# Earlier, tile-by-tile refill of weight slot 9 over the residual tiles, and a new place in the DMA order for the last row-scale store

A Trainium2 kernel in raw Bass, reviewed for correctness before it was run.

## The reference

~~~python
import math
import jax, jax.numpy as jnp
from jax import lax
import numpy as np
D_MODEL = 1024
BATCH = 1
SEQ = 512
DEPTH = 1
DEC_BATCH = 8
DEC_SEQ = 1
PAST_LEN = 4096
PAGE_SIZE = 128
D_MIX = D_MODEL
D_SSM = D_MIX // 2
D_GMLP = D_MIX - D_SSM
SSM_GROUP = 16
N_SSM_GROUPS = D_SSM // SSM_GROUP
SSM_STATE = 64
CHUNK = 128
N_GMLP_HEADS = 4
GMLP_HEAD = D_GMLP // N_GMLP_HEADS
N_EXPERT_GROUPS = 4
EXPERTS_PER_GROUP = 8
N_EXPERTS = N_EXPERT_GROUPS * EXPERTS_PER_GROUP
TOP_K_INNER = 2
D_EXPERT = D_MODEL // 2
D_IN = 2 * D_SSM + 2 * D_GMLP
EPS = 1e-6
DT_MIN = 1e-3
DT_MAX = 1e-1
kernel_name = 'hymba_s5_gmlp_hmoe_step'
def _rmsnorm(x, g):
    xf = x.astype(jnp.float32)
    y = xf * lax.rsqrt(jnp.mean(xf * xf, axis=-1, keepdims=True) + EPS) * g.astype(jnp.float32)
    return y.astype(x.dtype)
def _cplx_affine_combine(e1, e2):
    a1r, a1i, b1r, b1i = e1
    a2r, a2i, b2r, b2i = e2
    ar = a2r * a1r - a2i * a1i
    ai = a2r * a1i + a2i * a1r
    br = a2r * b1r - a2i * b1i + b2r
    bi = a2r * b1i + a2i * b1r + b2i
    return (ar, ai, br, bi)
def _ssm(xa, h0_re, h0_im, lam_re, lam_im, log_dt, b_re, b_im, c_re, c_im, d_skip):
    f32 = jnp.float32
    lam_re = lam_re.astype(f32)
    lam_im = lam_im.astype(f32)
    dt = jnp.exp(log_dt.astype(f32))[:, None]
    mag = jnp.exp(lam_re * dt)
    ang = lam_im * dt
    lb_re = mag * jnp.cos(ang)
    lb_im = mag * jnp.sin(ang)
    den = lam_re * lam_re + lam_im * lam_im
    nr = lb_re - 1.0
    ni = lb_im
    k_re = (nr * lam_re + ni * lam_im) / den
    k_im = (ni * lam_re - nr * lam_im) / den
    b_re = b_re.astype(f32)
    b_im = b_im.astype(f32)
    bb_re = k_re[:, :, None] * b_re - k_im[:, :, None] * b_im
    bb_im = k_re[:, :, None] * b_im + k_im[:, :, None] * b_re
    bu_re = jnp.einsum('nlgh,gph->nlgp', xa, bb_re)
    bu_im = jnp.einsum('nlgh,gph->nlgp', xa, bb_im)
    h0_re = h0_re.astype(f32)
    h0_im = h0_im.astype(f32)
    bu_re = bu_re.at[:, 0].add(lb_re * h0_re - lb_im * h0_im)
    bu_im = bu_im.at[:, 0].add(lb_re * h0_im + lb_im * h0_re)
    a_re = jnp.broadcast_to(lb_re, bu_re.shape)
    a_im = jnp.broadcast_to(lb_im, bu_im.shape)
    _, _, h_re, h_im = lax.associative_scan(_cplx_affine_combine, (a_re, a_im, bu_re, bu_im), axis=1)
    y = (jnp.einsum('nlgp,ghp->nlgh', h_re, c_re.astype(f32))
         - jnp.einsum('nlgp,ghp->nlgh', h_im, c_im.astype(f32))
         + d_skip.astype(f32) * xa)
    return y, h_re[:, -1], h_im[:, -1]
def _spatial_gate(v, w_s, b_s):
    n, l = v.shape[0], v.shape[1]
    n_chunks = -(-l // CHUNK)
    pad = n_chunks * CHUNK - l
    vp = jnp.pad(v, ((0, 0), (0, pad), (0, 0), (0, 0)))
    vp = vp.reshape(n, n_chunks, CHUNK, N_GMLP_HEADS, GMLP_HEAD)
    mask = jnp.tril(jnp.ones((CHUNK, CHUNK), dtype=bool))
    w = jnp.where(mask[None], w_s, jnp.zeros_like(w_s)).astype(v.dtype)
    s = jnp.einsum('hij,ncjhd->ncihd', w, vp) + jnp.transpose(b_s).astype(v.dtype)[None, None, :, :, None]
    return s.reshape(n, n_chunks * CHUNK, N_GMLP_HEADS, GMLP_HEAD)[:, :l]
def _moe(h, p):
    f32 = jnp.float32
    n, l, d = h.shape
    t = h.reshape(n * l, d)
    gl = (t @ p['w_router_group']).astype(f32) + p['b_router_group'].astype(f32)
    pg = jax.nn.softmax(gl, axis=-1)
    gi = jnp.argmax(gl, axis=-1)
    p_top = jnp.take_along_axis(pg, gi[:, None], axis=1)
    el = ((t @ p['w_router_expert']).astype(f32) + p['b_router_expert'].astype(f32))
    el = el.reshape(-1, N_EXPERT_GROUPS, EXPERTS_PER_GROUP)
    el_sel = jnp.take_along_axis(el, gi[:, None, None], axis=1)[:, 0]
    pe = jax.nn.softmax(el_sel, axis=-1)
    wv, wi = lax.top_k(pe, TOP_K_INNER)
    wv = wv / jnp.sum(wv, axis=-1, keepdims=True) * p_top
    eidx = gi[:, None] * EXPERTS_PER_GROUP + wi
    combine = jnp.einsum('tk,tke->te', wv, jax.nn.one_hot(eidx, N_EXPERTS, dtype=f32)).astype(t.dtype)
    out = jnp.zeros_like(t)
    for e in range(N_EXPERTS):
        a = t @ p['w_gate'][e]
        u = t @ p['w_up'][e]
        out = out + combine[:, e:e + 1] * ((jax.nn.silu(a) * u) @ p['w_down'][e])
    return out.reshape(n, l, d)
def _layer(x, h0_re, h0_im, p):
    n, l = x.shape[0], x.shape[1]
    dt = x.dtype
    hn = _rmsnorm(x, p['norm1_g'])
    z = hn @ p['w_in']
    xa, ga, ub, vb = jnp.split(z, [D_SSM, 2 * D_SSM, 2 * D_SSM + D_GMLP], axis=-1)
    xa_f = xa.astype(jnp.float32).reshape(n, l, N_SSM_GROUPS, SSM_GROUP)
    y_a, h_re, h_im = _ssm(xa_f, h0_re, h0_im, p['lam_re'], p['lam_im'], p['log_dt'],
                           p['ssm_b_re'], p['ssm_b_im'], p['ssm_c_re'], p['ssm_c_im'], p['ssm_d'])
    y_a = (jax.nn.gelu(y_a.reshape(n, l, D_SSM), approximate=False)
           * jax.nn.sigmoid(ga.astype(jnp.float32))).astype(dt)
    ub = jax.nn.gelu(ub, approximate=False)
    vb = jax.nn.gelu(vb, approximate=False).reshape(n, l, N_GMLP_HEADS, GMLP_HEAD)
    vb = _rmsnorm(vb, p['gmlp_norm_g'])
    s = _spatial_gate(vb, p['gmlp_w_s'], p['gmlp_b_s'])
    y_b = ub * s.reshape(n, l, D_GMLP)
    mix = jnp.concatenate([_rmsnorm(y_a, p['out_norm_ssm_g']), _rmsnorm(y_b, p['out_norm_gmlp_g'])], axis=-1)
    x = x + mix @ p['w_out']
    x = x + _moe(_rmsnorm(x, p['norm2_g']), p)
    return x, h_re, h_im, vb.reshape(n, l, D_GMLP)
def setup_inputs(seed: int = 0) -> dict:
    key = jax.random.key(seed)
    ks = jax.random.split(key, 32)
    f32 = jnp.float32
    nrm = lambda k, shape, scale: jax.random.normal(k, shape, f32) * scale
    n_idx = jnp.arange(SSM_STATE, dtype=f32)
    inp = {}
    inp['x_prompt'] = nrm(ks[0], (BATCH, SEQ, D_MODEL), 1.0)
    inp['x_sample'] = nrm(ks[1], (DEC_BATCH, DEC_SEQ, D_MODEL), 1.0)
    inp['state_ssm_re'] = nrm(ks[2], (DEPTH, DEC_BATCH, N_SSM_GROUPS, SSM_STATE), 0.5)
    inp['state_ssm_im'] = nrm(ks[3], (DEPTH, DEC_BATCH, N_SSM_GROUPS, SSM_STATE), 0.5)
    inp['norm1_g'] = 1.0 + nrm(ks[4], (DEPTH, D_MODEL), 0.01)
    inp['w_in'] = nrm(ks[5], (DEPTH, D_MODEL, D_IN), D_MODEL ** -0.5)
    inp['lam_re'] = -0.5 + nrm(ks[6], (DEPTH, N_SSM_GROUPS, SSM_STATE), 0.01)
    inp['lam_im'] = math.pi * n_idx + nrm(ks[7], (DEPTH, N_SSM_GROUPS, SSM_STATE), 0.01)
    inp['log_dt'] = jax.random.uniform(ks[8], (DEPTH, N_SSM_GROUPS), f32, math.log(DT_MIN), math.log(DT_MAX))
    inp['ssm_b_re'] = nrm(ks[9], (DEPTH, N_SSM_GROUPS, SSM_STATE, SSM_GROUP), (2 * SSM_GROUP) ** -0.5)
    inp['ssm_b_im'] = nrm(ks[10], (DEPTH, N_SSM_GROUPS, SSM_STATE, SSM_GROUP), (2 * SSM_GROUP) ** -0.5)
    inp['ssm_c_re'] = nrm(ks[11], (DEPTH, N_SSM_GROUPS, SSM_GROUP, SSM_STATE), (2 * SSM_STATE) ** -0.5)
    inp['ssm_c_im'] = nrm(ks[12], (DEPTH, N_SSM_GROUPS, SSM_GROUP, SSM_STATE), (2 * SSM_STATE) ** -0.5)
    inp['ssm_d'] = nrm(ks[13], (DEPTH, N_SSM_GROUPS, SSM_GROUP), 1.0)
    inp['gmlp_norm_g'] = 1.0 + nrm(ks[14], (DEPTH, N_GMLP_HEADS, GMLP_HEAD), 0.01)
    inp['gmlp_w_s'] = nrm(ks[15], (DEPTH, N_GMLP_HEADS, CHUNK, CHUNK), CHUNK ** -0.5)
    inp['gmlp_b_s'] = 1.0 + nrm(ks[16], (DEPTH, N_GMLP_HEADS, CHUNK), 0.1)
    inp['out_norm_ssm_g'] = 1.0 + nrm(ks[17], (DEPTH, D_SSM), 0.01)
    inp['out_norm_gmlp_g'] = 1.0 + nrm(ks[18], (DEPTH, D_GMLP), 0.01)
    inp['w_out'] = nrm(ks[19], (DEPTH, D_MIX, D_MODEL), D_MIX ** -0.5)
    inp['norm2_g'] = 1.0 + nrm(ks[20], (DEPTH, D_MODEL), 0.01)
    inp['w_router_group'] = nrm(ks[21], (DEPTH, D_MODEL, N_EXPERT_GROUPS), D_MODEL ** -0.5)
    inp['b_router_group'] = nrm(ks[22], (DEPTH, N_EXPERT_GROUPS), 0.01)
    inp['w_router_expert'] = nrm(ks[23], (DEPTH, D_MODEL, N_EXPERTS), D_MODEL ** -0.5)
    inp['b_router_expert'] = nrm(ks[24], (DEPTH, N_EXPERTS), 0.01)
    inp['w_gate'] = nrm(ks[25], (DEPTH, N_EXPERTS, D_MODEL, D_EXPERT), D_MODEL ** -0.5)
    inp['w_up'] = nrm(ks[26], (DEPTH, N_EXPERTS, D_MODEL, D_EXPERT), D_MODEL ** -0.5)
    inp['w_down'] = nrm(ks[27], (DEPTH, N_EXPERTS, D_EXPERT, D_MODEL), D_EXPERT ** -0.5)
    inp['final_norm_g'] = 1.0 + nrm(ks[28], (D_MODEL,), 0.01)
    return inp
def reference(x_prompt, x_sample, state_ssm_re, state_ssm_im, norm1_g, w_in, lam_re, lam_im, log_dt,
              ssm_b_re, ssm_b_im, ssm_c_re, ssm_c_im, ssm_d, gmlp_norm_g, gmlp_w_s, gmlp_b_s,
              out_norm_ssm_g, out_norm_gmlp_g, w_out, norm2_g, w_router_group, b_router_group,
              w_router_expert, b_router_expert, w_gate, w_up, w_down, final_norm_g):
    sdt = state_ssm_re.dtype
    xp = x_prompt
    xs = x_sample
    re_p, im_p, re_s, im_s, v_s = [], [], [], [], []
    zeros_state = jnp.zeros((x_prompt.shape[0], N_SSM_GROUPS, SSM_STATE), jnp.float32)
    for i in range(DEPTH):
        p = dict(norm1_g=norm1_g[i], w_in=w_in[i], lam_re=lam_re[i], lam_im=lam_im[i], log_dt=log_dt[i],
                 ssm_b_re=ssm_b_re[i], ssm_b_im=ssm_b_im[i], ssm_c_re=ssm_c_re[i], ssm_c_im=ssm_c_im[i],
                 ssm_d=ssm_d[i], gmlp_norm_g=gmlp_norm_g[i], gmlp_w_s=gmlp_w_s[i], gmlp_b_s=gmlp_b_s[i],
                 out_norm_ssm_g=out_norm_ssm_g[i], out_norm_gmlp_g=out_norm_gmlp_g[i], w_out=w_out[i],
                 norm2_g=norm2_g[i], w_router_group=w_router_group[i], b_router_group=b_router_group[i],
                 w_router_expert=w_router_expert[i], b_router_expert=b_router_expert[i],
                 w_gate=w_gate[i], w_up=w_up[i], w_down=w_down[i])
        xp, hr_p, hi_p, _ = _layer(xp, zeros_state, zeros_state, p)
        xs, hr_s, hi_s, vrows = _layer(xs, state_ssm_re[i], state_ssm_im[i], p)
        re_p.append(hr_p.astype(sdt))
        im_p.append(hi_p.astype(sdt))
        re_s.append(hr_s.astype(sdt))
        im_s.append(hi_s.astype(sdt))
        v_s.append(vrows)
    y_prompt = _rmsnorm(xp, final_norm_g)
    y_sample = _rmsnorm(xs, final_norm_g)
    return (y_prompt, y_sample, jnp.stack(re_p), jnp.stack(im_p), jnp.stack(re_s), jnp.stack(im_s), jnp.stack(v_s))
_drawn_inputs = setup_inputs
def setup_inputs(seed=0):
    import zlib
    import numpy as np
    out = dict(_drawn_inputs(seed))
    spreads = {}
    factors = {'norm1_g': 4.18,
     'lam_re': 4.241,
     'gmlp_norm_g': 5.839,
     'out_norm_ssm_g': 6.797,
     'out_norm_gmlp_g': 6.647,
     'norm2_g': 3.692,
     'b_router_group': 4.774,
     'b_router_expert': 5.1,
     'final_norm_g': 5.466}
    for name, (base, spread) in spreads.items():
        noise = np.random.default_rng([zlib.crc32(name.encode()), seed]).standard_normal(out[name].shape)
        drawn = base * np.exp(spread * noise) if base else spread * noise
        out[name] = __import__('jax').numpy.asarray(drawn.astype(out[name].dtype))
    for name, factor in factors.items():
        out[name] = (out[name] * factor).astype(out[name].dtype)
    return out
~~~

## The kernel before

This version passed the check below.

Parts that the change does not touch are left out, as marked.

~~~python
import itertools
import math
from contextlib import ExitStack
import concourse.bass as bass
from concourse import mybir
D = 1024
DS = 512
NP_, NS = 512, 8
NTOK = NP_ + NS
NT = 5
ROWS = [128, 128, 128, 128, NS]
KD = D // 128
NQ, NST = 16, 128
T = 4
NB = NP_ // T
UC = NB + 2 * NS
YC = NB + NS
HC = YC + 1
HALF = NTOK // 2
NH = 4
NG, EPG, NE = 4, 8, 32
DE = 512
C = 64
NX = 2 * NTOK // C
NSLOT, UNIT = 10, 4096
FRONT_SLOTS = 6
ARENA = FRONT_SLOTS * UNIT
EPS = 1e-6
EMPTY = 2048
ROW = DE + 4
TWO_PI = 2.0 * math.pi
TWO_PI_IN, PI_IN = 6.283185, 3.1415925
MAGIC = 12582912.0
# ... lines 34 to 36 left out
BIG = 1e38
def build(nc, a, o):
    f32, i32, bf16 = mybir.dt.float32, mybir.dt.int32, mybir.dt.bfloat16
    ALU, ACT, AX = mybir.AluOpType, mybir.ActivationFunctionType, mybir.AxisListType
    ctx = ExitStack()
    with ctx:
        def sb(name, shape, dt=f32):
            return ctx.enter_context(nc.sbuf_tensor(name, shape, dt))
        def sem(name):
            return ctx.enter_context(nc.semaphore(name))
        x2_d = nc.dram_tensor("x2_d", (2 * NTOK, ROW), f32, kind="Internal").ap()
        y2_d = nc.dram_tensor("y2_d", (2 * NTOK, D), f32, kind="Internal").ap()
        mem = sb("mem", [128, ARENA + 24928])
        ring = mem[:, 0:NSLOT * UNIT].rearrange("p (s n) -> p s n", n=UNIT)
        front_c = sb("front_c", [128, 3072])
        def cut(at, *shape):
# ... lines 53 to 66 left out
        QT = at_word(0, NQ, 2, 160)
        MT = at_word(5120, NQ, 128)
        U = at_word(7168, NQ, UC)
        H = at_word(9472, 2, NQ, HC)
# ... lines 71 to 80 left out
        CT = at_word(17440, 2, NQ, 16)
        xTg = at_word(17952, KD, NTOK)
        PT = at_word(17952, NQ, 2, NST)
# ... lines 84 to 86 left out
        rot = at_word(32768, 2, NQ, NB)
        junk = [at_word(41984 + D * t if t < 4 else 32768, D) for t in range(NT)]
        diag = at_word(33792, NT, 128)
        z4 = at_word(13856, 4, DS)[0:NS]
# ... lines 91 to 97 left out
        WT = at_word(47176, NH, 128)
# ... lines 99 to 122 left out
        gfb = view(18432, D)
        xg = view(19456, 2, ROW)
        xgT = view(21504, 2, KD, C)
        hT = view(22528, 2, 4, C)
        yst = cut(0, 2, DE)
        y_kept = cut(1024, D)
        gated = cut(2048, 2, DE)
        sg, hh = gated, gated
        yin = ring[:, 6:9, :].rearrange("p s (c n) -> p (s c) n", n=D)
        ident = sb("ident", [128, 128])
        tiny = sb("tiny", [128, 96])
# ... lines 134 to 148 left out
        LG = early(0, NT, 36)
# ... lines 150 to 171 left out
        brb = small(336, 36)
        xxg = view(17408, ROW)
        xyst = xxg[:, 0:DE]
        xhT = view(23040, 4, C)
        xxgT = view(23296, KD, C)
        xsg = view(23296, DE)
        xhh = xsg
        xprod = view(17408, 2 * NT, NE)
# ... lines 180 to 195 left out
        tokens = cut(1024, NTOK)[64:128]
        x2_root = tiny[:, 0:20].rearrange("p (t w) -> p t w", w=4)
        of_last = small(1016, 2, NT, 2, 2)
        cw3 = as_bf16(small(1056, NT * 2 * 4)).rearrange("p (t j e w) -> p t j e w", t=NT, j=2, e=2)
        tok_cw = tiny[64:128, 92:96]
        psA = ctx.enter_context(nc.psum_tensor("psA", [128, 4, 512], f32))
        psB = ctx.enter_context(nc.psum_tensor("psB", [128, 4, 512], f32))
# ... lines 203 to 212 left out
            sem, "vb_ps vbp_ps vb_ev z4_rdy vbs_sum".split())
        ptst_rdy, qt_rdy, turn_rdy, rot_rdy = map(sem, "ptst_rdy qt_rdy turn_rdy rot_rdy".split())
        xa_ps, ua_copied, ub_copied, pt_ps, pt_copied, m_ps, m_copied, v_ps, v_used = map(
            sem, "xa_ps ua_copied ub_copied pt_ps pt_copied m_ps m_copied v_ps v_used".split())
        ga_ps, sig_ev, gr, vbn, dec_rdy, dec_used, h_rdy, h0_rdy, hout_rdy = map(
            sem, "ga_ps sig_ev gr vbn dec_rdy dec_used h_rdy h0_rdy hout_rdy".split())
        s_ps, s_ev, ub_ps, u_ev, yb_rdy, sqb_rdy, sumb_ps, rtb_rdy, mixb_rdy = map(
            sem, "s_ps s_ev ub_ps u_ev yb_rdy sqb_rdy sumb_ps rtb_rdy mixb_rdy".split())
        y_ps, y_ev, ya_rdy, sqa_rdy, suma_ps, rta_rdy, mixa_rdy = map(
            sem, "y_ps y_ev ya_rdy sqa_rdy suma_ps rta_rdy mixa_rdy".split())
        o_ps, o_ev, o_sc = sem("o_ps"), sem("o_ev"), sem("o_sc")
        wo_used = sem("wo_used")
        n2sq, n2rt, rest_in, x2T_ps, x2T_ev, lg_ps, lg_ev, wr_rdy, rt_rdy = map(
            sem, "n2sq n2rt rest_in x2T_ps x2T_ev lg_ps lg_ev wr_rdy rt_rdy".split())
        ex_in, ex_out, oh_rdy, pre_ps, tot_ps, slot_rdy, tbl_ps, tbl_rdy = map(
            sem, "ex_in ex_out oh_rdy pre_ps tot_ps slot_rdy tbl_ps tbl_rdy".split())
        iota_rdy, vals_rdy, xslot_rdy, xtbl_ps, xtbl_rdy = map(
            sem, "iota_rdy vals_rdy xslot_rdy xtbl_ps xtbl_rdy".split())
        gu_half, ig_rdy, is_rdy, gu_part = map(sem, "gu_half ig_rdy is_rdy gu_part".split())
        xx_ig, xx_in, xx_T, xx_Tev, xx_gu, xx_sg, xx_h, xx_hT, xx_hTev, xx_dn, xx_y, xx_out = map(
            sem, ("xx_ig xx_in xx_T xx_Tev xx_gu xx_sg xx_h xx_hT xx_hTev xx_dn xx_y xx_out").split())
        xg_in = [sem(f"xg_in{u}") for u in range(2)]
        y_out = [sem(f"y_out{u}") for u in range(2)]
        xgT_ps, xgT_ev, gu_ps, sg_rdy, h_done, hT_ps, hT_ev, dn_ps, y_cp = map(
            sem, "xgT_ps xgT_ev gu_ps sg_rdy h_done hT_ps hT_ev dn_ps y_cp".split())
        y_in = [sem(f"y_in{t}") for t in range(NT)]
        x2_out, root_out, zero_out, tokens_rdy, cw3_rdy, cw_ps, picks_rdy, rest_out, y_last = map(
            sem, "x2_out root_out zero_out tokens_rdy cw3_rdy cw_ps picks_rdy rest_out y_last".split())
        f_acc, f_ps, f_sum, f_sq, f_rt, f_done, f_out = map(sem, "f_acc f_ps f_sum f_sq f_rt f_done f_out".split())
        block = ctx.enter_context(nc.Block())
        w_gu = a["w_gu"]
        w_dn = a["w_down"]
        ORDER = (0, 4, 1, 2, 3)
        LAST_ORDER = (0, 1, 4, 2, 3)
        LAST_PS = [psA[:, 0:2, :], psA[:, 2:4, :], psB[:, 0:2, :], psA[:, 0:2, :], psB[0:NS, 2:4, :]]
        IN_PSUM = (0, 1)
        PRIOR = {6: 2, 7: 3 + 3, 9: 3}
        PIECES = {0: ((0, 1), (1, 2), (2, 4)), 1: ((0, 2), (2, 4))}
        UNITS = [(0, 0), (0, 1)]
        for e in range(1, NE - 2):
            UNITS += [(e, 0), (e, 1), (e - 1, 2)]
        UNITS += [(NE - 3, 2)] + [(e, j) for e in range(NE - 2, NE) for j in range(3)]
        def place_of(e, j):
            q = UNITS.index((e, j))
            before = PRIOR.get(q % NSLOT, 0) + (len(PIECES.get(q % NSLOT, (0,))) - 1 if q >= NSLOT else 0)
            return q % NSLOT, (q // NSLOT + 1 + before) * 16
        X_ROWS = [3, 2]
        IN_GROUP = [0, 1, 2, 2, 3, 3, 3, 3]
        def as8(s):
            return ring[:, s, :].rearrange("p (k n) -> p k n", k=KD)
        def as4(s):
            return ring[:, s, :].rearrange("p (k n) -> p k n", k=4)
        def by_pair(ps):
            return ps[:, :, :].rearrange("p a (b c) -> p (a b) c", c=256)
        def xsrc(t):
            return (a["x_prompt"][0, t * 128:(t + 1) * 128, :] if t < 4
                    else a["x_sample"].rearrange("b l d -> (b l) d"))
        def u_copy(ql, e, half):
            ps = (psA, psB)[half]
            src = ps[32 * ql:32 * ql + 32, :, 0:256].rearrange("p (m h) (b j) -> p j m h b", h=2, j=T)[:, 3 - e]
            dst = U[32 * e:32 * e + 32, :, NS:NS + NB].rearrange("p (x l) (h b) -> p l x h b", l=4, h=2)[:, ql, 2 * half:2 * half + 2]
            return dst, src
        U_SAMPLE = {3: 0, 0: NS + NB}
        def u_sample(ql, e, half):
            at, ps = U_SAMPLE[e], (psA, psB)[half]
            src = ps[32 * ql:32 * ql + 32, :, 256:256 + NS].rearrange("p (m h) n -> p h m n", h=2)[:, 1]
            dst = U[32 * e:32 * e + 32, :, at:at + NS].rearrange("p (x l) n -> p l x n", l=4)[:, ql, 2 * half:2 * half + 2]
            return dst, src
        own = {0: psA[:, 2:4, :], 1: psB[:, 0:2, :], 2: psB[:, 2:4, :], 3: psA[:, 2:4, :], 4: psA[:, 0:2, :]}
        def x2_rows(t):
            return x2_d[256 * t:256 * t + 2 * ROWS[t], :].rearrange("(p h) n -> p h n", h=2)
        def stored(eng, n, u):
            if not isinstance(n, int) or n > 0:
                eng.wait_ge(y_out[u], n * 16)
        @block.sync
        def _(sp):
            def unit(s, src):
                sp.dma_start(src[0], src[1]).then_inc(w_full[s], 16)
            for k in range(KD):
                sp.dma_start(xTg[:, k, :], a["x_T"][k]).then_inc(in_k[IN_GROUP[k]], 16)
                sp.dma_start(as8(6)[:, k, :], a["w_vb"][k]).then_inc(in_k[IN_GROUP[k]], 16)
            for t in range(NT):
                sp.dma_start(x2[0:ROWS[t], t, :], xsrc(t)).then_inc(x_in[t // 3], 16)
            unit(7, (ring[:, 7, :], a["w_xa"]))
            sp.wait_ge(vbp_ps, 1)
            unit(6, (ring[:, 6, :], a["w_ga"]))
            sp.wait_ge(xa_ps, 4)
            unit(7, (ring[:, 7, :], a["w_ub"]))
            sp.wait_ge(ga_ps, 4)
            unit(6, (ring[:, 6, :], a["w_out"][1]))
            sp.wait_ge(vbn, NT)
            sp.dma_start(o[6].rearrange("o b l n -> (o b l) n"), vbs[0:NS]).then_inc(st_out, 16)
            sp.wait_ge(hout_rdy, 1)
            for r in range(2):
                sp.dma_start(o[2 + r], hfin[:, r]).then_inc(st_out, 16)
                sp.dma_start(o[4 + r], hnew[:, r]).then_inc(st_out, 16)
            sp.wait_ge(consts, 5)
            sp.dma_start(y2_d[0:1024, :].rearrange("(a p) n -> p a n", p=128), zeros.unsqueeze(1).to_broadcast([128, 8, D])).then_inc(zero_out, 16)
            sp.dma_start(y2_d[1024:2 * NTOK, :], zeros[0:2 * NTOK - 1024]).then_inc(zero_out, 16)
            sp.wait_ge(ub_ps, 4)
            unit(7, (ring[:, 7, :], a["w_out"][0]))
            def load(q):
                e, j = UNITS[q]
                s = q % NSLOT
                unit(s, (ring[:, s, :], w_dn[e] if j == 2 else w_gu[2 * e + j]))
            def load_by_blocks(q):
                e, j = UNITS[q]
                s = q % NSLOT
                for k in range(4):
                    block = slice(2 * DE * k, 2 * DE * k + 2 * DE)
                    unit(s, (ring[:, s, block], (w_dn[e] if j == 2 else w_gu[2 * e + j])[:, block]))
            def store_x2(n):
                t = ORDER[n]
                sp.wait_ge(o_ev, n + 1)
                sp.dma_start(x2_rows(t)[:, :, 0:DE], x2[0:ROWS[t], t, :].rearrange("p (h n) -> p h n", h=2)).then_inc(x2_out, 16)
            sp.wait_ge(s_ev, NH)
            sp.dma_start(g2, a["norm2_g"]).then_inc(rest_in, 16)
            sp.dma_start(brb[:, 0:NG], a["b_router_group"].to_broadcast([128, NG])).then_inc(rest_in, 16)
            sp.dma_start(brb[:, NG:], a["b_router_expert"].to_broadcast([128, NE])).then_inc(rest_in, 16)
            sp.wait_ge(mixb_rdy, 4)
            sp.dma_start(wr, a["w_router"]).then_inc(rest_in, 16)
            sp.wait_ge(y_ps, 4)
            for q in range(3):
                load(q)
            sp.wait_ge(ya_rdy, 1)
            for q in (3, 4, 5, 8):
                load(q)
            for n in range(NT - 1):
                store_x2(n)
            sp.wait_ge(wo_used, 1)
            load(6)
            sp.wait_ge(o_ev, NT)
            sp.dma_start(x2_rows(3)[:, 0, 0:DE], x2[:, 3, 0:DE]).then_inc(x2_out, 16)
            sp.wait_ge(o_ps, NT + 1)
            load_by_blocks(7)
            sp.wait_ge(x2_out, 16 * (NT + 1))
            sp.wait_ge(n2sq, NT + 1)
            load_by_blocks(9)
            def load_piece(q, n):
                e, j = UNITS[q]
                s = q % NSLOT
                k0, k1 = PIECES[s][n]
                sp.dma_start(ring[:, s, 2 * DE * k0:2 * DE * k1],
                             (w_dn[e] if j == 2 else w_gu[2 * e + j])[:, 2 * DE * k0:2 * DE * k1]).then_inc(w_full[s], 16)
            sp.wait_ge(gu_part, 1)
            load_piece(NSLOT, 0)
            sp.wait_ge(gu_part, 2)
            load_piece(NSLOT, 1)
            sp.wait_ge(gu_half, 1)
            load_piece(NSLOT, 2)
            sp.wait_ge(gu_part, 3)
            load_piece(NSLOT + 1, 0)
            sp.wait_ge(gu_ps, 1)
            load_piece(NSLOT + 1, 1)
            for q in range(NSLOT + 2, 3 * NE):
                e_old, j_old = UNITS[q - NSLOT]
                if j_old == 0:
                    sp.wait_ge(gu_half, e_old + 1)
                elif j_old == 1:
                    sp.wait_ge(gu_ps, e_old + 1)
                else:
                    sp.wait_ge(dn_ps, e_old + 1)
                load(q)
            sp.dma_start(gfb, a["final_norm_g"].unsqueeze(0).to_broadcast([128, D])).then_inc(rest_in, 16)
            sp.wait_ge(gu_ps, NE - 2)
            sp.wait_ge(dn_ps, NE - 2)
            def residual(t):
                sp.dma_start(x2[0:ROWS[t], t, :].rearrange("p (h n) -> p h n", h=2), x2_rows(t)[:, :, 0:DE]).then_inc(y_in[t], 16)
            for t in LAST_ORDER[0:3]:
                residual(t)
            sp.wait_ge(rest_out, 1)
            for u in range(2):
                sp.wait_ge(y_out[u], 16 * (NE // 2 - 1))
            for n, t in enumerate(LAST_ORDER):
# ... lines 387 to 391 left out
            for n, t in enumerate(LAST_ORDER):
                sp.wait_ge(f_done, n + 1)
                dst = o[0][0, t * 128:(t + 1) * 128, :] if t < 4 else o[1].rearrange("b l d -> (b l) d")
                sp.dma_start(dst, x2[0:ROWS[t], t, :]).then_inc(f_out, 16)
            sp.wait_ge(f_out, 16 * NT)
        @block.scalar
        def _(act):
            A = nc.scalar.activation
# ... lines 400 to 439 left out
            def squares(t):
                v = vb[:, t, :] if t < 4 else vbs[0:NS]
                for h in range(NH):
                    A(vsq[:, t, 128 * h:128 * h + 128] if t < 4 else vsq_s[h][0:NS], v[:, 128 * h:128 * h + 128], ACT.Square,
                      accum_out=st[0:ROWS[t], 24 + 4 * t + h:25 + 4 * t + h])
            act.wait_ge(vb_ev, 4)
# ... lines 446 to 523 left out
            def square(n, t):
                r = ROWS[t]
                act.wait_ge(o_ev, n + 1)
                A(squared[n % 2][0:r], x2[0:r, t, :], ACT.Square, accum_out=ss[0:r, 0, t:t + 1]).then_inc(n2sq, 1)
                act.wait_ge(n2sq, n + 1)
                A(ss[0:r, 1, t:t + 1], ss[0:r, 0, t:t + 1], ACT.Sqrt, scale=1.0 / D, bias=epsc[0:r, :]).then_inc(n2rt, 1)
            def store_root(n, t):
                r = ROWS[t]
                act.wait_ge(rt_rdy, n + 1 if n < NT - 1 else NT + 1)
                act.dma_start(x2_rows(t)[:, :, DE:ROW], x2_root[0:r, t:t + 1, :].to_broadcast([r, 2, 4])).then_inc(root_out, 16)
            def x2T_copy(n, t):
                act.wait_ge(x2T_ps, n + 1)
                r = ROWS[t]
                if t < 4:
                    A(hn2T[:, :, 0:r], own[t].rearrange("p a (b n) -> p (a b) n", n=128), ACT.Copy).then_inc(x2T_ev, 1)
                else:
                    A(hn2T_s, own[t][:, 0, 0:KD * NS].rearrange("p (k n) -> p k n", k=KD), ACT.Copy).then_inc(x2T_ev, 1)
            square(0, 0)
            act.wait_ge(o_ps, 2)
            for g in range(4):
                ins = A(tsm[g // 2][:, g % 2, :], own[4][32 * g:32 * g + NS, 0, :], ACT.Copy)
            ins.then_inc(o_sc, 1)
            x2T_copy(0, 0)
            act.wait_ge(o_ev, 2)
            store_root(0, 0)
            for n in range(1, NT - 1):
                square(n, ORDER[n])
                x2T_copy(n, ORDER[n])
                store_root(n, ORDER[n])
            act.wait_ge(o_ev, NT)
            A(squared[0][:, 0:512], x2[:, 3, 0:512], ACT.Square, accum_out=half_ss).then_inc(n2sq, 1)
            for h in range(2):
                act.wait_ge(x2T_ps, NT + h)
                if h:
                    act.wait_ge(o_ev, NT + 1)
                    act.dma_start(x2_rows(3)[:, 1, 0:DE], x2[:, 3, DE:D]).then_inc(x2_out, 16)
                A(hn2T[:, 4 * h:4 * h + 4, :], own[3][:, h, :].rearrange("p (b n) -> p b n", n=128), ACT.Copy).then_inc(x2T_ev, 1)
            A(squared[0][:, 512:1024], x2[:, 3, 512:1024], ACT.Square, accum_out=ss[:, 0, 3:4]).then_inc(n2sq, 1)
            act.wait_ge(n2sq, NT + 1)
            act.wait_ge(rt_rdy, NT)
            A(ss[:, 1, 3:4], ss[:, 0, 3:4], ACT.Sqrt, scale=1.0 / D, bias=half_mean).then_inc(n2rt, 1)
            store_root(NT - 1, 3)
            act.wait_ge(ex_in, 1)
            A(ex[:, :, :], ex[:, :, :], ACT.Exp).then_inc(ex_out, 1)
            A(fx[:, 0:1], epsc[:, :], ACT.Silu)
            act.wait_ge(xtbl_rdy, 1)
            def further(x0, x1, other):
                with act.If(x0 < x1), act.Fori(x0, x1) as x:
                    act.wait_ge(xx_gu, x + 1)
                    A(xsg[64:128], other[0:64, 1, :], ACT.Silu, scale=xxg[0:64, DE:DE + 1]).then_inc(xx_sg, 1)
                    act.wait_ge(xx_hT, x + 1)
                    A(xhT, other[:, 2, 0:256].rearrange("p (k c) -> p k c", k=4), ACT.Copy).then_inc(xx_hTev, 1)
                    act.wait_ge(xx_dn, x + 1)
                    A(xyst, other[:, 0, :], ACT.Copy).then_inc(xx_y, 1)
            def tile_step(s, i, u, before=True):
                ps, other = (psA, psB)[u], (psA, psB)[1 - u]
                x0 = act.value_load(xb[0:1, bass.ds(s, 1)], min_val=0, max_val=NX)
                x1 = act.value_load(xb[0:1, bass.ds(s + 1, 1)], min_val=0, max_val=NX)
                further(x0, x1, other)
                act.wait_ge(gu_ps, s + 1)
                A(sg[64:128, u, :], ps[0:64, 1, :], ACT.Silu, scale=root_of[0:64, u:u + 1]).then_inc(sg_rdy, 1)
                if before:
                    tail(s - 1, i, 1 - u)
            def tail(s, n_stored, u):
                ps = (psA, psB)[u]
                act.wait_ge(hT_ps, s + 1)
                A(hT[:, u, :, :], ps[:, 2, 0:256].rearrange("p (k c) -> p k c", k=4), ACT.Copy).then_inc(hT_ev, 1)
                act.wait_ge(dn_ps, s + 1)
                stored(act, n_stored, u)
                A(yst[:, u, :], ps[:, 3, :], ACT.Copy).then_inc(y_cp, 1)
            tile_step(0, 0, 0, before=False)
            tile_step(1, 0, 1)
            tile_step(2, 0, 0)
            with act.Fori(1, NE // 2 - 2) as i:
                tile_step(i * 2 + 1, i, 1)
                tile_step(i * 2 + 2, i, 0)
            tile_step(NE - 3, NE // 2 - 2, 1)
            tail(NE - 3, NE // 2 - 2, 1)
# ... lines 602 to 620 left out
            for n, t in enumerate(LAST_ORDER):
                r = ROWS[t]
                if t in IN_PSUM:
                    act.wait_ge(f_ps, n + 1)
                    total = LAST_PS[t]
                else:
                    act.wait_ge(f_sum, n + 1 - len(IN_PSUM))
                    total = x2[0:r, t, :].rearrange("p (a n) -> p a n", a=2)
                A(yin[0:r, 2 * t, :].rearrange("p (a n) -> p a n", a=2), total, ACT.Square, accum_out=fx[0:r, t:t + 1]).then_inc(f_sq, 1)
                act.wait_ge(f_sq, n + 1)
                A(ss[0:r, 2, t:t + 1], fx[0:r, t:t + 1], ACT.Sqrt, scale=1.0 / D, bias=epsc[0:r, :]).then_inc(f_rt, 1)
        @block.vector
        def _(dve):
            V = nc.vector
# ... lines 635 to 641 left out
            def ts(out, x, s1, s2, op1, op2=None):
                return V.tensor_scalar(out, x, s1, s2, op1) if op2 is None else V.tensor_scalar(out, x, s1, s2, op1, op2)
            V.memset(epsc[:, :], EPS)
            V.memset(halfpi[:, :], math.pi / 2)
# ... lines 646 to 677 left out
            P = lambda r, e: Lp[:, r, :, e]
# ... lines 679 to 700 left out
            def input_map(r):
                link(tt(prod1, Lb(0), Bx(r), ALU.mult))
                link(tt(prod2, Lb(1), Bx(1 - r), ALU.mult))
                for g in range(2):
                    h = slice(64 * g, 64 * g + 64)
                    ins = tt(PTst[h, :, r, :, 16 * g:16 * g + 16], prod1[h], prod2[h],
                             ALU.subtract if r == 0 else ALU.add)
                return ins
            link(input_map(0))
# ... lines 710 to 740 left out
            def output_map(r):
                link(tt(prodq1, Lq(0), Cx(r), ALU.mult))
                link(tt(prodq2, Lq(1), Cx(1 - r), ALU.mult))
                for g in range(2):
                    h = slice(64 * g, 64 * g + 64)
                    ins = tt(QTe[h, :, r, :, 16 * g:16 * g + 16], prodq1[h], prodq2[h], ALU.subtract)
                return ins
# ... lines 748 to 768 left out
            for t in range(NT):
                r = ROWS[t]
                v = vb[:, t, :] if t < 4 else vbs[0:NS]
                for h in range(NH):
                    hs = slice(128 * h, 128 * h + 128)
                    ins = V.scalar_tensor_tensor(v[:, hs], v[:, hs], st[0:r, 44 + 4 * t + h:45 + 4 * t + h], gmg[0:r, hs],
                                                 ALU.mult, ALU.mult)
# ... lines 776 to 779 left out
            for w in range(4):
                q4 = slice(4 * w, 4 * w + 4)
                B = [T4[:, w % 2, k].rearrange("p (q b) -> p q b", q=4) for k in range(4)]
                F = [T4[:, w % 2, k] for k in range(4)]
# ... lines 784 to 820 left out
            def add_square(sq, ready, m):
                dve.wait_ge(ready, m + 1)
                ins = tt(sq[:, 0, :], sq[:, 0, :], sq[:, m, :], ALU.add)
                if m < 3:
                    link(ins)
                else:
                    ins.then_inc(ready, 1)
            for m in range(4):
# ... lines 829 to 874 left out
            def root(n, t):
                r = ROWS[t]
                dve.wait_ge(n2rt, n + 1)
                V.reciprocal(x2_root[0:r, t, :], ss[0:r, 1, t:t + 1].to_broadcast([r, 4])).then_inc(rt_rdy, 1)
            def first_of(oh, hit, count):
                n = hit.shape[-1]
                link(V.tensor_tensor_scan(count, one32[0:hit.shape[0], 0:n], hit, 0.0, ALU.mult, ALU.add))
                return V.scalar_tensor_tensor(oh, count, 1.0, hit, ALU.is_equal, ALU.mult)
            def top_two(n, t):
                r = ROWS[t]
                dve.wait_ge(lg_ps, n + 1)
                dve.wait_ge(rt_rdy, n + 1 if n < NT - 1 else NT + 1)
                lg = own[t][0:r, 0, 64 * n:64 * n + 36]
                ins = V.scalar_tensor_tensor(LG[0:r, t, :], lg, x2_root[0:r, t, 0:1], brb[0:r], ALU.mult, ALU.add)
                ins.then_inc(lg_ev, 1)
                dve.wait_ge(lg_ev, n + 1)
                gl, el = LG[0:r, t, 0:NG], LG[0:r, t, NG:]
                top = rs[0:r, 0, t:t + 1]
                link(V.tensor_reduce(top, gl, AX.X, ALU.max))
                link(V.tensor_scalar(s4[0:r, 0, :], gl, top, None, ALU.is_ge))
                link(first_of(s4[0:r, 2, :], s4[0:r, 0, :], s4[0:r, 1, :]))
                link(V.tensor_scalar(s4[0:r, 2, :], s4[0:r, 2, :], -1.0, BIG, ALU.add, ALU.mult))
                mine, hit1, count1, hit2, count2 = (s32[0:r, k, :] for k in range(5))
                link(tt(mine.rearrange("p (g e) -> p g e", g=NG), el.rearrange("p (g e) -> p g e", g=NG),
                        s4[0:r, 2, :].unsqueeze(2).to_broadcast([r, NG, EPG]), ALU.add))
                link(V.max(m8[0:r, t, :], mine))
                oh1, oh2 = oh12[0:r, t, 0, :], oh12[0:r, t, 1, :]
                m1, m2 = m8[0:r, t, 0:1], m8[0:r, t, 1:2]
# ... lines 903 to 912 left out
            def place(n, t):
# ... lines 914 to 918 left out
                tt(row_oh[0:r, t], rank_at[0:r].unsqueeze(1).to_broadcast([r, 2, C]),
                   Wp[0:r, t, :].unsqueeze(2).to_broadcast([r, 2, C]), ALU.is_equal).then_inc(slot_rdy, 1)
            for n, t in enumerate(ORDER[0:4]):
                if t < 4:
                    dve.wait_ge(o_ps, n + 1)
                    dve.wait_ge(x_in[t // 3], X_ROWS[t // 3] * 16)
                    x2t = x2[:, t, :].rearrange("p (h n) -> p h n", h=2)
                    ins = tt(x2t, own[t], x2t, ALU.add)
                else:
                    dve.wait_ge(o_sc, 1)
                    dve.wait_ge(x_in[1], X_ROWS[1] * 16)
# ... lines 930 to 949 left out
            place(3, 2)
            dve.wait_ge(n2sq, NT)
            V.tensor_scalar(half_mean, half_ss, 1.0 / D, EPS, ALU.mult, ALU.add).then_inc(rt_rdy, 1)
            add_half(1)
            root(4, 3)
# ... lines 955 to 966 left out
            R = lambda j: rs[:, j, :]
            tt(ex[:, :, 0:NG], LG[:, :, 0:NG], R(0).unsqueeze(2).to_broadcast([128, NT, NG]), ALU.subtract)
            tt(ex[:, :, NG], m8[:, :, 1], m8[:, :, 0], ALU.subtract).then_inc(ex_in, 1)
            W = lambda ap: ap.rearrange("p t j -> p (t j)")
# ... lines 971 to 974 left out
            link(V.tensor_scalar(xt, xt, MAGIC, None, ALU.add))
            link(V.tensor_scalar(xt, xt, -MAGIC, 0.0, ALU.add, ALU.max))
            link(V.tensor_tensor_scan(xs, one32, xt, 0.0, ALU.mult, ALU.add))
            V.tensor_copy(xb[0:1, 1:NE + 1], xs[0:1]).then_inc(xslot_rdy, 1)
# ... lines 979 to 1002 left out
            def xT_copy(s, u):
                dve.wait_ge(xgT_ps, s + 1)
                V.tensor_copy(root_of[:, u:u + 1], xg[:, u, DE:DE + 1])
                turned_rows(xgT[:, u], (psA, psB)[u][:, 0, :]).then_inc(xgT_ev, 1)
            def further_xT(x, ps):
# ... lines 1008 to 1010 left out
            def further(x0, x1, ps, other, turned=False):
                with dve.If(x0 < x1), dve.Fori(x0, x1) as x:
                    if not turned:
                        further_xT(x, ps)
                    dve.wait_ge(xx_sg, x + 1)
                    gated_by(xhh[0:64], xsg[64:128], other[64:128, 1, :], xxg[64:128, DE:DE + 1]).then_inc(xx_h, 1)
                    if turned:
                        with dve.If(x + 1 < x1):
# ... lines 1019 to 1093 left out
            def scaled(n, t):
                r = ROWS[t]
                total = LAST_PS[t] if t in IN_PSUM else x2[0:r, t, :].rearrange("p (a n) -> p a n", a=2)
                dve.wait_ge(f_rt, n + 1)
                link(V.reciprocal(ss[0:r, 3, t:t + 1], ss[0:r, 2, t:t + 1]))
# ... lines 1099 to 1107 left out
            scaled(NT - 1, LAST_ORDER[NT - 1])
        @block.gpsimd
        def _(pool):
            G = nc.gpsimd
# ... lines 1112 to 1158 left out
            ins.then_inc(vals_rdy, 1)
            pool.wait_ge(x2_out, 16 * (NT + 1))
            pool.wait_ge(root_out, 16 * NT)
            pool.wait_ge(tbl_rdy, 1)
            def gather(dst, rows_ap):
# ... lines 1164 to 1170 left out
            def wait_before(signal, count):
                count = count if isinstance(count, int) else pool.to_reg(count)
                pool.wait_ge(tbl_rdy, 1)
                pool.wait_ge(signal, count)
            def fetch_first(s):
                gather(xg[:, s, :], tbl[:, s, 0:1]).then_inc(xg_in[s], 16)
            def fetch(s, u):
                G.tensor_copy(ig[:, u:u + 1], tbl[:, bass.ds(s, 1), 0]).then_inc(ig_rdy, 1)
                wait_before(ig_rdy, s - 1)
                gather(xg[:, u, :], ig[:, u:u + 1]).then_inc(xg_in[u], 16)
            def store(s, n_stored, u):
                stored(pool, n_stored, u)
# ... lines 1183 to 1233 left out
            G.memset(igx[:, 0:1], 0).then_inc(rest_out, 1)
        @block.tensor
        def _(pe):
            def mm(out, lhsT, rhs, start, stop):
                return nc.tensor.matmul(out, lhsT, rhs, start=start, stop=stop, skip_group_check=True)
            def tr(out, in_):
                p = in_.shape[0]
                b0 = in_.base_partition() if callable(in_.base_partition) else in_.base_partition
                return nc.tensor.transpose(out, in_, ident[b0:b0 + p, b0:b0 + p])
            def keep_busy(n, out=psB[:, 1, 0:128]):
# ... lines 1244 to 1270 left out
            BLOCKS, EVEN = ((0, 256), (256, NTOK)), ((0, HALF), (HALF, NTOK))
            pe.wait_ge(w_full[7], 16)
            for m in range(4):
# ... lines 1274 to 1277 left out
                if m == 3:
                    pe.wait_ge(z4_rdy, 1)
                to_T((psA, psB)[m // 2], 2 * (m % 2), as8(7), m, BLOCKS, hn_rdy if m == 0 else None).then_inc(xa_ps, 1)
            pe.wait_ge(ptst_rdy, 1)
            pe.wait_ge(ua_copied, 2)
# ... lines 1283 to 1290 left out
            for x in range(4):
                for r in range(3):
                    for j in range(4):
                        q = 4 * x + j
                        out = psA[32 * j:32 * j + 32, 3, 128 * x:128 * x + 128]
                        if r < 2:
                            ins = mm(out, PTst[:, q, r, 0, :], QT[:, q, r, 0:128], r == 0, False)
                        else:
                            ins = mm(out[:, 0:32], Dd[0:32, q, :], ident[0:32, 0:32], False, True)
            ins.then_inc(m_ps, 1)
# ... lines 1301 to 1328 left out
            for m in range(4):
                if m < 2:
                    pe.wait_ge(sig_ev, m + 3)
                else:
                    pe.wait_ge(u_ev, m - 1)
                to_T(psA, 2 * (m % 2), as8(7), m, EVEN).then_inc(ub_ps, 1)
# ... lines 1335 to 1360 left out
            def out_half(t, j, halves=(0, 1)):
                for h in halves:
                    for k in range(4):
                        if t == 0:
                            pe.wait_ge(mixb_rdy if j else mixa_rdy, k + 1)
                        ins = mm(own[t][:, h, :], mix[j][:, k, 128 * t:128 * t + 128],
                                 wo[j][:, k, 512 * h:512 * h + 512], j == 1 and k == 0, j == 0 and k == 3)
                return ins
            def turn(n, t):
                r = ROWS[t]
                pe.wait_ge(o_ev, n + 1)
                for k in range(KD):
                    ins = tr(own[t][:, k // 4, 128 * (k % 4):128 * (k % 4) + r] if t < 4 else own[t][:, 0, NS * k:NS * k + NS],
                             x2[0:r, t, 128 * k:128 * k + 128])
                ins.then_inc(x2T_ps, 1)
            def turn_half(h):
                pe.wait_ge(o_ev, NT + h)
                for k in range(4):
                    ins = tr(own[3][:, h, 128 * k:128 * k + 128], x2[:, 3, 512 * h + 128 * k:512 * h + 128 * k + 128])
                ins.then_inc(x2T_ps, 1)
            def logits_half(h):
                pe.wait_ge(x2T_ev, NT + h)
# ... lines 1383 to 1394 left out
            def logits(n, t):
                r = ROWS[t]
                pe.wait_ge(x2T_ev, n + 1)
                for k in range(KD):
                    ins = mm(own[t][0:r, 0, 64 * n:64 * n + 36], hn2T[:, k, 0:r] if t < 4 else hn2T_s[:, k, :], wr[:, k, :], k == 0, k == KD - 1)
                ins.then_inc(lg_ps, 1)
            def count_before(n, t):
# ... lines 1402 to 1404 left out
                for m in range(n):
                    b = ORDER[m]
                    mm(out, oneb[0:ROWS[b], 0:r], ohb[0:ROWS[b], b, :], m == 0, False)
                mm(out, trib[0:r, 0:r], ohb[0:r, t, :], n == 0, True).then_inc(pre_ps, 1)
# ... lines 1409 to 1450 left out
            pe.wait_ge(slot_rdy, 4)
            for n, t in enumerate(ORDER[0:4]):
                table_rows(t, n == 0, False)
            keep_busy(6)
# ... lines 1455 to 1475 left out
            def gate_up(out, xT, e, half=None, halfway=None):
                for k in range(KD):
                    if k == 4 and halfway:
                        halfway()
                    unit, count = place_of(e, k // 4)
                    if k % 4 == 0:
                        pe.wait_ge(w_full[unit], count)
                    w = as8(unit)
                    mm(out[0:64], xT[:, k, :], w[:, 2 * (k % 4), :], k == 0, k == KD - 1)
                    ins = mm(out[64:128], xT[:, k, :], w[:, 2 * (k % 4) + 1, :], k == 0, k == KD - 1)
# ... lines 1486 to 1494 left out
            def down(out, hT_, e):
                unit, count = place_of(e, 2)
                pe.wait_ge(w_full[unit], count)
                for k in range(4):
                    for h in range(2):
                        ins = mm(out[64 * h:64 * h + 64], hT_[:, k, :], as4(unit)[:, k, 512 * h:512 * h + 512], k == 0, k == 3)
                return ins
            def wait_before(signal, count):
                count = count if isinstance(count, int) else pe.to_reg(count)
                pe.wait_ge(slot_rdy, 1)
                pe.wait_ge(signal, count)
# ... lines 1506 to 1510 left out
            def further(x0, x1, ps, other, e, n_xT=0, n_h=0, turned=False):
                with pe.If(x0 < x1), pe.Fori(x0, x1) as x:
# ... lines 1513 to 1526 left out
                    if turned:
                        with pe.If(x + 1 < x1):
                            used_further(x + 1)
                            turn_further(x + 1, ps)
                    else:
                        used_further(x + 1)
            def turn_rows(s):
                wait_before(xg_in[s % 2], (s // 2 + 1) * 16)
                x_T((psA, psB)[s % 2][:, 0, :], xg[:, s % 2, :]).then_inc(xgT_ps, 1)
            def bound(k):
# ... lines 1537 to 1555 left out
            keep_busy(5)
            pe.wait_ge(xg_in[0], 16)
            x_T(psA[:, 0, :], xg[:, 0, :]).then_inc(xgT_ps, 1)
            further_table()
# ... lines 1560 to 1614 left out
_NAMES = ['x_prompt', 'x_sample', 'x_T', 'w_xa', 'w_ga', 'w_ub', 'w_vb', 'pack', 'b_T', 'c_T', 'ws_T', 'gmlp_norm_g',
          'gmlp_b_s', 'w_out', 'norm2_g', 'w_router', 'b_router_group', 'b_router_expert', 'w_gu', 'w_down', 'final_norm_g']
_OUTS = [(1, NP_, D), (NS, 1, D), (128, NQ), (128, NQ), (128, NS, NQ), (128, NS, NQ), (1, NS, 1, DS)]
def kernel(**inputs):
# ... lines 1619 to 1654 left out
    for name in _NAMES:
        v = np.ascontiguousarray(given[name])
        arrays[f"in_{name}"] = v
        args[name] = nc.dram_tensor(f"in_{name}", v.shape, mybir.dt.from_np(v.dtype), kind="ExternalInput").ap()
    outs = [nc.dram_tensor(f"out_{i}", s, mybir.dt.float32, kind="ExternalOutput").ap() for i, s in enumerate(_OUTS)]
# ... lines 1660 to 1666 left out
~~~

## The change

The residual tiles of `x2` occupy the same words as ring slot 9, so the expert weights for that slot previously waited until every tile was finished. The change loads slot 9 in four blocks, each as soon as the tile under it has been stored to `x2_d`, transposed and squared. The final `x2_root` store moves from the scalar queue to the sync queue, between two halves of the slot 7 load. The last slot 9 block is held until the first gather has landed, so that the gather gets DMA bandwidth first.

~~~diff
--- before.py
+++ after.py
@@ -245,9 +245,9 @@
         ORDER = (0, 4, 1, 2, 3)
         LAST_ORDER = (0, 1, 4, 2, 3)
         LAST_PS = [psA[:, 0:2, :], psA[:, 2:4, :], psB[:, 0:2, :], psA[:, 0:2, :], psB[0:NS, 2:4, :]]
         IN_PSUM = (0, 1)
-        PRIOR = {6: 2, 7: 3 + 3, 9: 3}
+        PRIOR = {6: 2, 7: 3 + 1, 9: 3}
         PIECES = {0: ((0, 1), (1, 2), (2, 4)), 1: ((0, 2), (2, 4))}
         UNITS = [(0, 0), (0, 1)]
         for e in range(1, NE - 2):
             UNITS += [(e, 0), (e, 1), (e - 1, 2)]
@@ -314,14 +314,18 @@
             def load(q):
                 e, j = UNITS[q]
                 s = q % NSLOT
                 unit(s, (ring[:, s, :], w_dn[e] if j == 2 else w_gu[2 * e + j]))
-            def load_by_blocks(q):
+            def load_blocks(q, k0, k1):
                 e, j = UNITS[q]
                 s = q % NSLOT
-                for k in range(4):
-                    block = slice(2 * DE * k, 2 * DE * k + 2 * DE)
-                    unit(s, (ring[:, s, block], (w_dn[e] if j == 2 else w_gu[2 * e + j])[:, block]))
+                words = slice(2 * DE * k0, 2 * DE * k1)
+                unit(s, (ring[:, s, words], (w_dn[e] if j == 2 else w_gu[2 * e + j])[:, words]))
+            def reuse_tile(n):
+                sp.wait_ge(x2_out, 16 * max(n + 1, 2))
+                sp.wait_ge(x2T_ps, n + 1)
+                sp.wait_ge(n2sq, n + 1)
+                load_blocks(9, ORDER[n], ORDER[n] + 1)
             def store_x2(n):
                 t = ORDER[n]
                 sp.wait_ge(o_ev, n + 1)
                 sp.dma_start(x2_rows(t)[:, :, 0:DE], x2[0:ROWS[t], t, :].rearrange("p (h n) -> p h n", h=2)).then_inc(x2_out, 16)
@@ -336,19 +340,27 @@
                 load(q)
             sp.wait_ge(ya_rdy, 1)
             for q in (3, 4, 5, 8):
                 load(q)
-            for n in range(NT - 1):
-                store_x2(n)
+            store_x2(0)
+            store_x2(1)
+            reuse_tile(0)
+            store_x2(2)
+            reuse_tile(2)
+            store_x2(3)
+            reuse_tile(3)
             sp.wait_ge(wo_used, 1)
             load(6)
             sp.wait_ge(o_ev, NT)
             sp.dma_start(x2_rows(3)[:, 0, 0:DE], x2[:, 3, 0:DE]).then_inc(x2_out, 16)
             sp.wait_ge(o_ps, NT + 1)
-            load_by_blocks(7)
+            load_blocks(7, 0, 2)
+            sp.wait_ge(rt_rdy, NT + 1)
+            sp.dma_start(x2_rows(3)[:, :, DE:ROW], x2_root[:, 3:4, :].to_broadcast([128, 2, 4])).then_inc(root_out, 16)
+            load_blocks(7, 2, 4)
             sp.wait_ge(x2_out, 16 * (NT + 1))
-            sp.wait_ge(n2sq, NT + 1)
-            load_by_blocks(9)
+            sp.wait_ge(xg_in[0], 16)
+            load_blocks(9, 3, 4)
             def load_piece(q, n):
                 e, j = UNITS[q]
                 s = q % NSLOT
                 k0, k1 = PIECES[s][n]
@@ -561,9 +573,8 @@
             A(squared[0][:, 512:1024], x2[:, 3, 512:1024], ACT.Square, accum_out=ss[:, 0, 3:4]).then_inc(n2sq, 1)
             act.wait_ge(n2sq, NT + 1)
             act.wait_ge(rt_rdy, NT)
             A(ss[:, 1, 3:4], ss[:, 0, 3:4], ACT.Sqrt, scale=1.0 / D, bias=half_mean).then_inc(n2rt, 1)
-            store_root(NT - 1, 3)
             act.wait_ge(ex_in, 1)
             A(ex[:, :, :], ex[:, :, :], ACT.Exp).then_inc(ex_out, 1)
             A(fx[:, 0:1], epsc[:, :], ACT.Silu)
             act.wait_ge(xtbl_rdy, 1)
~~~

## The check

The check is the build for the chip, then a run in the instruction-level simulator with its race detector on. The run must end, and the outputs must be finite and agree with the reference within bounds. The ways it can end:

A. it passes
B. a data race: two accesses to the same memory (SBUF, PSUM or DRAM) that nothing orders, a PSUM bank conflict among them
C. a semaphore race: a wait that different increments can meet, or an increment or clear that is not ordered with a wait and can change what the wait sees
D. deadlock or hang: instructions wait on each other for ever, whether the build finds the cycle, the simulator stops, or the run times out
E. NaN or inf turns up in an output or on the way
F. wrong values: finite, but they differ from the reference by more than the check allows
G. a read of memory that was never written or still holds another tile's data, or an access out of bounds
H. the build refuses the kernel: no space, an operand or instruction that the hardware rules do not allow, or a check of the builder such as low-precision accumulation
I. the chip stops the program with an error

## The review, before the run

**Shared completion semaphore `x2_out` (least trust).** Six DMAs increment it. Sync issues tiles 0, 4, 1 and 2 through `store_x2(0..3)`, and later the first half of tile 3. The scalar queue issues the second half of tile 3: `act.dma_start(x2_rows(3)[:, 1, 0:DE], x2[:, 3, DE:D]).then_inc(x2_out, 16)`.

Before the change, the waits shown used only the full total, `16 * (NT + 1)` = 96, which needs all six. The new `reuse_tile` adds partial waits: 32 for n=0, 48 for n=2, 64 for n=3. Counting sync's own stores, each value equals everything sync has issued. `max(n + 1, 2)` covers the two stores in flight at n=0.

The scalar store is the problem. It waits for `x2T_ps` and for `act.wait_ge(o_ev, NT + 1)`, which come from PE and DVE. In the code shown, neither engine waits in this phase for sync's stores or for its pass through `reuse_tile`. Nothing therefore orders the scalar increment after store 3 or after sync's wait.

At `reuse_tile(3)`, stores 0, 1 and 2 give 48. The scalar store's 16 makes 64 while store 3 may still be reading `x2` tile 2. Sync could then issue `load_blocks(9, 2, 3)` over that source. The waits for `x2T_ps` and `n2sq` cover PE and ACT reads, not the store's read.

The waits for 32 and 48 have the same weakness. In simulated time store 3 probably lands well before `o_ev` reaches 6, so values would likely be right. A detector that goes by order would still see a wait that two different sets of increments can meet. The Trainium skill's "DMA: Bandwidth & Descriptors" page warns against in-flight DMAs sharing one semaphore for this reason.

**Other uses of `x2` tiles 0 to 3.** A block is 2\*512 = 1024 words, equal to D. The `junk` offset 41984 fits `x2` starting at 36864 = 9\*4096, so block t lies over tile t.
- `n2sq >= n+1` and `x2T_ps >= n+1` match `square` and `turn` for tile ORDER[n]. Safe.
- Tile 3 drops the explicit `n2sq` wait. However, `rt_rdy >= 6` comes from `root(4, 3)`, which follows `n2rt` 5. That follows ACT's `n2sq` wait for NT+1 and its `x2T_ps` wait for NT+1. Safe.

**`w_full` counts.**
- Slot 9 gets three early blocks plus one, 64 in all. `PRIOR[9] = 3` gives (1+3)\*16 = 64.
- Slot 7 gets three earlier loads plus two halves, 80 in all. `PRIOR[7] = 4` gives 80.
- PE waits only for full totals, and later laps shift equally. Safe.

**`root_out`.** Four scalar stores and one sync store make 80. The pool waits for the total, `16 * NT`, so mixing queues is harmless here.

**`x2_root` tile 3.** DVE raises `rt_rdy` to 4 over the first four roots, to 5 with `half_mean` and to 6 with `root(4, 3)`. Sync waits for NT+1 = 6 before reading. The source and destination patterns equal the removed `store_root(NT - 1, 3)`. Safe.

**Deadlock.** Sync waits for `xg_in[0] >= 16`. The first gather needs `x2_out` 96, `root_out` 80 and `tbl_rdy`. Sync has issued its share of both DMA totals by then, and the table work needs no slot 9 weights. Safe.

**`xg_in[0]`.** The next gather into buffer 0 follows consumption of the first, so it cannot stand in for the first. Safe.

**Slot 7.** Both halves still follow `o_ps >= NT + 1`, the end of the `w_out` matmuls. Safe.

**Shapes, numerics, PSUM.** Slices of `w_gu` and `w_dn` keep matching source and destination widths. No arithmetic or bank use changes.

Chances: A 0.28, B 0.07, C 0.58, D 0.02, E 0.01, F 0.02, G 0.01, H 0.01, I 0.00.

Forecast: C.

## The result

The version failed with a semaphore race.

~~~text
SemaphoreRace: Activation (I-595) increments semaphore 237:x2_out from 80 to 96 and is not ordered after SP (I-113)'s wait for it >= 32, which can be met by SP (I-108) (incremented it to 16), SP (I-110) (incremented it to 32) and also by SP (I-110) (incremented it to 32) and this update: on hardware the wait may pass after either.
~~~

## The repair

A later version passed the same check. Against the failing version:

~~~diff
--- before.py
+++ after.py
@@ -348,18 +348,20 @@
             reuse_tile(2)
             store_x2(3)
             reuse_tile(3)
             sp.wait_ge(wo_used, 1)
             load(6)
             sp.wait_ge(o_ev, NT)
             sp.dma_start(x2_rows(3)[:, 0, 0:DE], x2[:, 3, 0:DE]).then_inc(x2_out, 16)
             sp.wait_ge(o_ps, NT + 1)
             load_blocks(7, 0, 2)
+            sp.wait_ge(o_ev, NT + 1)
+            sp.dma_start(x2_rows(3)[:, 1, 0:DE], x2[:, 3, DE:D]).then_inc(x2_out, 16)
             sp.wait_ge(rt_rdy, NT + 1)
             sp.dma_start(x2_rows(3)[:, :, DE:ROW], x2_root[:, 3:4, :].to_broadcast([128, 2, 4])).then_inc(root_out, 16)
             load_blocks(7, 2, 4)
             sp.wait_ge(x2_out, 16 * (NT + 1))
             sp.wait_ge(xg_in[0], 16)
             load_blocks(9, 3, 4)
             def load_piece(q, n):
                 e, j = UNITS[q]
                 s = q % NSLOT
@@ -560,21 +562,18 @@
             store_root(0, 0)
             for n in range(1, NT - 1):
                 square(n, ORDER[n])
                 x2T_copy(n, ORDER[n])
                 store_root(n, ORDER[n])
             act.wait_ge(o_ev, NT)
             A(squared[0][:, 0:512], x2[:, 3, 0:512], ACT.Square, accum_out=half_ss).then_inc(n2sq, 1)
             for h in range(2):
                 act.wait_ge(x2T_ps, NT + h)
-                if h:
-                    act.wait_ge(o_ev, NT + 1)
-                    act.dma_start(x2_rows(3)[:, 1, 0:DE], x2[:, 3, DE:D]).then_inc(x2_out, 16)
                 A(hn2T[:, 4 * h:4 * h + 4, :], own[3][:, h, :].rearrange("p (b n) -> p b n", n=128), ACT.Copy).then_inc(x2T_ev, 1)
             A(squared[0][:, 512:1024], x2[:, 3, 512:1024], ACT.Square, accum_out=ss[:, 0, 3:4]).then_inc(n2sq, 1)
             act.wait_ge(n2sq, NT + 1)
             act.wait_ge(rt_rdy, NT)
             A(ss[:, 1, 3:4], ss[:, 0, 3:4], ACT.Sqrt, scale=1.0 / D, bias=half_mean).then_inc(n2rt, 1)
             act.wait_ge(ex_in, 1)
             A(ex[:, :, :], ex[:, :, :], ACT.Exp).then_inc(ex_out, 1)
             A(fx[:, 0:1], epsc[:, :], ACT.Silu)
             act.wait_ge(xtbl_rdy, 1)
~~~

## Which parts matter

Each of these was run through the same check:

- only the part of the repair at lines 357 to 357 (from `sp.wait_ge(rt_rdy, NT + 1)`) of the failing version: failed with a data race ("RaceCondition: Single-core race (core 0) / WRITE(x2_d) without proper synchronization with prior op WRITE(x2_d) that updates x2_out to 96, but this WRITE only waited on x2_out >= 0. Both are SDMA packets (numbered per (queue, engine) ring, over the whole run, in the order their producers registered them): prior is packets on HWDGE queue of SP (qSPDynamicHW) engines 0,1,2,3,4,5,6,7,8,9,10,11,12,13,14,15 (#54 on engine 0); current is packets on HWDGE queue of Activation (qActDynamicHW) engines 0,1,2,3,4,5,6,7,8,9,10,11,12,13,14,15 (#10 on engine 0): differ")
- only the part of the repair at lines 569 to 571 (from `if h:`) of the failing version: deadlocked ("DeadlockException: Deadlock detected! / simulate(): machine quiescent with 47 timeline(s) still parked — deadlock: /   core 0 I-137: parked on SemWait { wait: SyncWait { sync_type: semaphore, id: 237, ant_name: Some("x2_out"), wait_mode: sem_ge_imm, wait_value: Some(96), wait_reg: None }, receive_overhead_ns: 0 }")

## Why

**The fault.** `reuse_tile` adds waits for part of a count that two engines fill: `sp.wait_ge(x2_out, 16 * max(n + 1, 2))`. Six DMAs raise `x2_out` by 16 each. Sync issues five of them: `store_x2(0)` to `store_x2(3)` and the first half of tile 3. The scalar queue issues the sixth: `act.dma_start(x2_rows(3)[:, 1, 0:DE], x2[:, 3, DE:D]).then_inc(x2_out, 16)`.

In the version before, the printed waits on `x2_out` asked for `16 * (NT + 1)` = 96. Only all six DMAs together give 96, so mixing the queues did no harm.

**The arithmetic of the message.** For n=0 the wait is 16 * max(1, 2) = 32. Sync has by then issued two stores, for ORDER[0] = 0 and ORDER[1] = 4. The author's sum is 16 + 16 from those two, which the tool shows as SP I-108 and I-110. The other sum is I-110 plus the scalar store I-595, also 32, with I-108 not finished. Sync could then issue `load_blocks(9, ORDER[n], ORDER[n] + 1)` over tile 0 while its store is still in flight.

An order of the scalar store after sync's wait would exclude that sum. The store waits for `x2T_ps` and for `act.wait_ge(o_ev, NT + 1)`, which come from PE and DVE. No printed line makes them wait for sync to pass `reuse_tile`, and the tool confirms that no such order exists. Sync's own later stores are harmless, because program order puts them after the wait.

The waits for 48 and 64 have the same form, although the tool names only the one for 32. The message has I-595 taking the count from 80 to 96. The five sync stores had therefore landed first, and in that run the wrong sum did not occur. The checker objects to the missing order.

**The repair.** The second half of tile 3 is now issued by sync, after all three `reuse_tile` calls. All six increments then come from one program, and none that follows a wait can help to meet it. At each partial wait the value equals everything issued so far, so it can be met only when all of those stores have landed. This cures the fault; it does not merely silence the check.

The added `sp.wait_ge(o_ev, NT + 1)` keeps the order after the DVE write of that half. The scalar copy that follows in the same loop loses its direct `o_ev` wait. It stays ordered through `x2T_ps`, since `turn_half` itself waits for `o_ev` at NT + h.

**The parts.** Both hunks are needed.
- With only the sync store added, both queues write the same rows of `x2_d`, and the run fails with a data race between those writes.
- With only the scalar lines removed, five DMAs give 80. The wait for 96 is never met, and the run deadlocks.

The slot 7 halves, the `PRIOR` change, the moved `root_out` store and the `xg_in[0]` wait are untouched by the repair and pass with it.

**Not settled.** Whether the 48 and 64 waits would have been reported in turn was not run. Which of the instructions waiting for 96 is I-137 is not shown. Separate semaphores for the two engines would be another repair, not run.

## On a chip

Sync could issue the refill of a block of slot 9 while the store of that tile to `x2_d` is still in flight; that this would put weight words into the stored residual is not shown. The Trainium skill's page "DMA: Bandwidth & Descriptors" reports stale data on trn2 when DMAs in flight share one semaphore, and the code gives no order that excludes the wrong sum here. How likely the timing is on a chip is not shown, since in the simulated run the scalar increment came last.

## The review in hindsight

The review forecast the right letter for the right reason. The deciding step was to list every incrementer of `x2_out` by engine, and then to ask of the one outside sync: "Nothing therefore orders the scalar increment after store 3 or after sync's wait." It compared the old wait, 96, which needs all six DMAs, with the new 32, 48 and 64, which do not.

It worked its example at the wait for 64, while the tool reported the wait for 32. The review covered that with "The waits for 32 and 48 have the same weakness", so this is a difference of example and not a flaw. Its guess that the values would likely be right in simulated time fits the message's count from 80 to 96.

It also separated the harmless case properly. `root_out` is likewise fed by two queues, but its wait asks for the full 80, and that part passed unchanged in the repaired version.

## What to carry to other kernels

When a change adds a wait for part of a semaphore's total, list every increment of that semaphore on every engine. For each one not counted in the wait, find the line that orders it after the wait or after the increments that the wait counts. Where two queues share a semaphore, a wait for the total of all increments needs every one of them, while a partial wait may be met by a different set unless something orders the other increments after it or after the increments that it counts. Issuing all its DMAs from the waiting engine removed the ambiguity here because each partial wait asks for everything issued before it, which has to be checked too: a wait for less than that could still be met by a later DMA's increments. The old issue must be removed together with adding the new one: here either half alone failed.
